# Splitting the PSUM evacuation of the first-pass PE transposes into two pieces

A Trainium2 kernel in raw Bass for eight cores, reviewed for correctness before it was run.

## The reference

~~~python
import jax, jax.numpy as jnp
from jax import lax
import numpy as np
D_MODEL = 1024
BATCH = 8
SEQ = 2048
DEPTH = 1
DEC_BATCH = 128
DEC_SEQ = 8
PAST_LEN = 16384
PAGE_SIZE = 128
D_CONV = D_MODEL
CONV_WIDTH = 3
POOL_WINDOWS = (2, 4, 8, 16)
N_POOL_GROUPS = len(POOL_WINDOWS)
D_POOL = D_MODEL
POOL_GROUP = D_POOL // N_POOL_GROUPS
POOL_BUF = max(POOL_WINDOWS) - 1
D_FF = 4 * D_MODEL
D_IN_ALL = 3 * D_CONV + D_POOL + 2 * D_MODEL
EPS = 1e-6
kernel_name = "gated_conv_pool_hybrid_step"
def rmsnorm(x, g):
    xf = x.astype(jnp.float32)
    r = lax.rsqrt(jnp.mean(xf * xf, axis=-1, keepdims=True) + EPS)
    return (xf * r * g.astype(jnp.float32)).astype(x.dtype)
def short_gated_conv(xv, b, c, buf, w_conv):
    T = xv.shape[1]
    z = c * xv
    zc = jnp.concatenate([buf.astype(z.dtype), z], axis=1)
    y = zc[:, 0:T] * w_conv[0]
    for k in range(1, CONV_WIDTH):
        y = y + zc[:, k:k + T] * w_conv[k]
    return b * y, zc[:, -(CONV_WIDTH - 1):]
def multiscale_pool(u, buf, start_pos, w_pool_group, pool_scale):
    Bsz, T, _ = u.shape
    uc = jnp.concatenate([buf.astype(u.dtype), u], axis=1)
    cs = jnp.cumsum(uc.astype(jnp.float32), axis=1)
    cs = jnp.concatenate([jnp.zeros((Bsz, 1, D_POOL), jnp.float32), cs], axis=1)
    pos = start_pos + jnp.arange(T, dtype=jnp.int32)
    uf = u.astype(jnp.float32)
    off = POOL_BUF + 1
    groups = []
    for gi, w in enumerate(POOL_WINDOWS):
        sl = slice(gi * POOL_GROUP, (gi + 1) * POOL_GROUP)
        win_sum = cs[:, off:off + T, sl] - cs[:, off - w:off - w + T, sl]
        count = jnp.minimum(w, pos + 1).astype(jnp.float32)[None, :, None]
        groups.append(win_sum / count - uf[:, :, sl])
    pooled = jnp.stack(groups, axis=2)
    y = jnp.einsum('btgi,gio->btgo', pooled, w_pool_group.astype(jnp.float32))
    y = y.reshape(Bsz, T, D_POOL) * pool_scale.astype(jnp.float32)
    return y.astype(u.dtype), uc[:, -POOL_BUF:]
def layer(x, conv_buf, pool_buf, start_pos, g_pre_mix, w_in, b_gate, w_conv, w_out_conv,
          w_pool_group, pool_scale, w_o, g_post_mix, g_pre_mlp, w_up, w_down, g_post_mlp):
    h = rmsnorm(x, g_pre_mix)
    p = h @ w_in
    o = 0
    xv = p[..., o:o + D_CONV]; o += D_CONV
    bg = p[..., o:o + D_CONV]; o += D_CONV
    cg = p[..., o:o + D_CONV]; o += D_CONV
    u = p[..., o:o + D_POOL]; o += D_POOL
    gate_pre = p[..., o:o + 2 * D_MODEL]
    ya, conv_new = short_gated_conv(xv, bg, cg, conv_buf, w_conv)
    ya = ya @ w_out_conv
    yb, pool_new = multiscale_pool(u, pool_buf, start_pos, w_pool_group, pool_scale)
    gates = jax.nn.sigmoid((gate_pre + b_gate).astype(jnp.float32)).astype(x.dtype)
    merged = gates[..., :D_MODEL] * ya + gates[..., D_MODEL:] * yb
    x = x + rmsnorm(merged @ w_o, g_post_mix)
    h2 = rmsnorm(x, g_pre_mlp)
    f = jnp.square(jax.nn.relu(h2 @ w_up)) @ w_down
    x = x + rmsnorm(f, g_post_mlp)
    return x, conv_new, pool_new
def setup_inputs(seed: int = 0) -> dict:
    key = jax.random.key(seed)
    ks = jax.random.split(key, 16)
    n = jax.random.normal
    f32 = jnp.float32
    return {
        "x_prompt": n(ks[0], (BATCH, SEQ, D_MODEL), f32),
        "x_sample": n(ks[1], (DEC_BATCH, DEC_SEQ, D_MODEL), f32),
        "state_conv": n(ks[2], (DEPTH, DEC_BATCH, CONV_WIDTH - 1, D_CONV), f32),
        "state_pool": n(ks[3], (DEPTH, DEC_BATCH, POOL_BUF, D_POOL), f32),
        "g_pre_mix": 1.0 + 0.05 * n(ks[4], (DEPTH, D_MODEL), f32),
        "w_in": n(ks[5], (DEPTH, D_MODEL, D_IN_ALL), f32) * D_MODEL ** -0.5,
        "b_gate": 0.1 * n(ks[6], (DEPTH, 2 * D_MODEL), f32),
        "w_conv": n(ks[7], (DEPTH, CONV_WIDTH, D_CONV), f32) * CONV_WIDTH ** -0.5,
        "w_out_conv": n(ks[8], (DEPTH, D_CONV, D_MODEL), f32) * D_CONV ** -0.5,
        "w_pool_group": n(ks[9], (DEPTH, N_POOL_GROUPS, POOL_GROUP, POOL_GROUP), f32) * POOL_GROUP ** -0.5,
        "pool_scale": 1.0 + 0.05 * n(ks[10], (DEPTH, D_POOL), f32),
        "w_o": n(ks[11], (DEPTH, D_MODEL, D_MODEL), f32) * D_MODEL ** -0.5,
        "g_post_mix": 1.0 + 0.05 * n(ks[12], (DEPTH, D_MODEL), f32),
        "g_pre_mlp": 1.0 + 0.05 * n(ks[13], (DEPTH, D_MODEL), f32),
        "w_up": n(ks[14], (DEPTH, D_MODEL, D_FF), f32) * D_MODEL ** -0.5,
        "w_down": n(ks[15], (DEPTH, D_FF, D_MODEL), f32) * D_FF ** -0.5,
        "g_post_mlp": 1.0 + 0.05 * n(jax.random.fold_in(key, 99), (DEPTH, D_MODEL), f32),
    }
def reference(x_prompt, x_sample, state_conv, state_pool, g_pre_mix, w_in, b_gate, w_conv,
              w_out_conv, w_pool_group, pool_scale, w_o, g_post_mix, g_pre_mlp, w_up, w_down,
              g_post_mlp):
    yp, ys = x_prompt, x_sample
    nb_p = x_prompt.shape[0]
    conv_p, pool_p, conv_s, pool_s = [], [], [], []
    for l in range(DEPTH):
        params = (g_pre_mix[l], w_in[l], b_gate[l], w_conv[l], w_out_conv[l], w_pool_group[l],
                  pool_scale[l], w_o[l], g_post_mix[l], g_pre_mlp[l], w_up[l], w_down[l],
                  g_post_mlp[l])
        zero_conv = jnp.zeros((nb_p, CONV_WIDTH - 1, D_CONV), x_prompt.dtype)
        zero_pool = jnp.zeros((nb_p, POOL_BUF, D_POOL), x_prompt.dtype)
        yp, cp, pp = layer(yp, zero_conv, zero_pool, 0, *params)
        ys, cs_, ps = layer(ys, state_conv[l], state_pool[l], PAST_LEN, *params)
        conv_p.append(cp); pool_p.append(pp); conv_s.append(cs_); pool_s.append(ps)
    new_conv_prompt = jnp.stack(conv_p, axis=0)
    new_pool_prompt = jnp.stack(pool_p, axis=0)
    new_conv_sample = jnp.stack(conv_s, axis=0)
    new_pool_sample = jnp.stack(pool_s, axis=0)
    return (yp, ys, new_conv_prompt, new_pool_prompt, new_conv_sample, new_pool_sample)
~~~

## The kernel before

This version passed the check below.

Parts that the change does not touch are left out, as marked.

~~~python
import numpy as np
from contextlib import ExitStack
import concourse.bass as bass
import concourse.mybir as mybir
from concourse.bass_utils import run_bass_kernel_spmd
F32 = mybir.dt.float32
BF16 = mybir.dt.bfloat16
ALU = mybir.AluOpType
AF = mybir.ActivationFunctionType
SZ = {F32: 4, BF16: 2}
D = 1024
KC = 8
DFF = 4096
EPS = 1e-6
NCORES = 8
POOL_W = (2, 4, 8, 16)
def _prod(xs):
    r = 1
    for x in xs:
        r *= int(x)
    return r
class _Op:
    __slots__ = ("eng", "fn", "deps", "signal", "pos", "dma", "name", "sig", "wait_val")
    def __init__(self, eng, fn, name):
        self.eng = eng
        self.fn = fn
        self.deps = set()
        self.signal = True
        self.pos = None
        self.dma = None
# ... lines 31 to 33 left out
class Prog:
    ENG = ("pe", "act", "dve", "pool", "sp")
# ... lines 36 to 78 left out
    def _acc1(self, op, key, lo, hi, p0, p1, is_write):
# ... lines 80 to 96 left out
        self.recs[key] = new
    def add(self, eng, fn, reads=(), writes=(), signal=True, name="", dma=None):
        op = _Op(eng, fn, name)
        op.signal = signal
        op.dma = dma
        for ap in reads:
# ... lines 103 to 109 left out
    def dma(self, q, out, in_, semkey, name="", is_output=False, deps=(), **kw):
# ... lines 111 to 117 left out
        return op
    def mm(self, out, lhsT, rhs, start, stop, signal=None):
        sig = stop if signal is None else signal
        return self.add("pe", lambda e: e.matmul(out, lhsT, rhs, start=start, stop=stop),
                        reads=[lhsT, rhs], writes=[out], signal=sig, name="mm")
    def tr(self, out, in_, ident, signal=True):
        return self.add("pe", lambda e: e.transpose(out, in_, ident), reads=[in_, ident], writes=[out],
                        signal=signal, name="tr")
    def act(self, out, in_, func, bias=None, scale=None, accum_out=None, name="act"):
        kw = {}
# ... lines 128 to 133 left out
        rd = [in_] + [x for x in (bias, scale) if x is not None and not isinstance(x, (int, float))]
        wr = [out] + ([accum_out] if accum_out is not None else [])
        return self.add("act", lambda e: e.activation(out, in_, func, **kw), reads=rd, writes=wr, name=name)
    def tt(self, eng, out, in0, in1, op, name="tt"):
        return self.add(eng, lambda e: e.tensor_tensor(out, in0, in1, op), reads=[in0, in1], writes=[out], name=name)
    def ts(self, eng, out, in0, s1, s2, op0, op1=None, name="ts"):
# ... lines 140 to 143 left out
    def stt(self, eng, out, in0, scalar, in1, op0, op1, name="stt"):
        rd = [in0, in1] + ([scalar] if not isinstance(scalar, (int, float)) else [])
        return self.add(eng, lambda e: e.scalar_tensor_tensor(out, in0, scalar, in1, op0, op1),
                        reads=rd, writes=[out], name=name)
# ... lines 148 to 153 left out
    def emit(self, stack):
        nc = self.nc
        sems = {}
        for e in ("pe", "act", "dve", "pool"):
            sems[e] = stack.enter_context(nc.semaphore("s_" + e))
        for k in self.dma_cnt:
            sems[("dma", k)] = stack.enter_context(nc.semaphore("d_" + str(k)))
# ... lines 161 to 163 left out
        for e in self.ENG:
            c = 0
            for op in self.streams[e]:
                if op.dma is None and op.fn is not None and op.signal:
                    c += 1
                    op.sig = c
            nxt = None
            for op in reversed(self.streams[e]):
                if op.dma is None and op.fn is not None:
                    if op.signal:
                        nxt = op.sig
                    op.wait_val = nxt
        nwait = 0
        for e in self.ENG:
            eng = self.engs[e]
            waited = {}
            for op in self.streams[e]:
                need = {}
                for d in op.deps:
                    if d.dma is not None:
                        key = ("dma", d.dma[0])
                        val = d.dma[1]
                    else:
                        if d.eng == "pe" and e == "pe":
                            continue
# ... lines 189 to 199 left out
                if op.fn is not None:
                    ins = op.fn(eng)
                    if op.dma is not None:
                        ins.then_inc(sems[("dma", op.dma[0])], 16)
                    elif op.signal:
                        ins.then_inc(sems[e], 1)
        return nwait
# ... lines 207 to 220 left out
NTILE_A = 8
NTILE_B = 9
NFIRST = 12
JORDER = (0, 1, 2, 3, 4, 5, 6, 7)
class Ring:
# ... lines 226 to 234 left out
    def pump(self):
        while self.nxt < min(len(self.plan), self.limit) and self.spare:
            s = self.spare.pop(0)
            key = self.plan[self.nxt]
            assert key not in self.slot, key
# ... lines 240 to 249 left out
    def free(self, key):
        self.spare.append(self.slot.pop(key))
        self.pump()
class Banks:
# ... lines 254 to 272 left out
def build_program():
    nc = bass.Bass("TRN2", target_bir_lowering=False)
    P = Prog(nc)
    NP = 1024
    NSEQ = 16
    TMAX = NP + 128
    def din(name, shape):
        return nc.dram_tensor(name, list(shape), F32, kind="ExternalInput").ap()
    def dout(name, shape):
        return nc.dram_tensor(name, list(shape), F32, kind="ExternalOutput").ap()
    x_p = din("x_p", [2 * NP, D])
    x_s = din("x_s", [128, D])
    xbT = din("xbT", [128, KC, TMAX])
    scT = din("scT", [128, KC, 32])
    spT = din("spT", [128, KC, 240])
    cst = din("cst", [128, 64])
    g_pre_mlp = din("g_pre_mlp", [D])
# ... lines 290 to 298 left out
    y_s = dout("y_s", [128, D])
    ncpT = dout("ncpT", [128, KC, 2])
    nppT = dout("nppT", [128, KC, 15])
    ncsT = dout("ncsT", [128, KC, 32])
    npsT = dout("npsT", [128, KC, 240])
    r_dr = nc.dram_tensor("r_dr", [NTILE_B, 128], F32, kind="Internal").ap()
    wd_bf = nc.dram_tensor("wd_bf", [32, 128, 1024], BF16, kind="Internal").ap()
    stack = ExitStack()
    with stack:
        A_ACT = 0
        A_AP = 1 * KC * TMAX * 2
        A_PL = 2 * KC * TMAX * 2
        A_MG = 3 * KC * TMAX * 2
        A_X1 = 32 * TMAX * 2
        A_H = A_X1 + NTILE_B * 4096
        A_END = A_H + KC * TMAX * 2
        AR = stack.enter_context(nc.sbuf_tensor("AR", [128, A_END // 2], BF16))
        NSLOT = 22
        WS = stack.enter_context(nc.sbuf_tensor("WS", [128, NSLOT * 1024], BF16))
        WPG = stack.enter_context(nc.sbuf_tensor("WPG", [128, 4, 2, 256], BF16))
        TM = stack.enter_context(nc.sbuf_tensor("TM", [128, 20608 // 2], BF16))
        GBC = stack.enter_context(nc.sbuf_tensor("GBC", [128, 2, D], F32))
        IDB = stack.enter_context(nc.sbuf_tensor("IDB", [128, 128], BF16))
        IDF = stack.enter_context(nc.sbuf_tensor("IDF", [128, 128], F32))
        CS = stack.enter_context(nc.sbuf_tensor("CS", [128, 66], F32))
        STT_ = stack.enter_context(nc.sbuf_tensor("STAT", [128, 64], F32))
        RC = stack.enter_context(nc.sbuf_tensor("RC", [128, 64], F32))
        ZST = stack.enter_context(nc.sbuf_tensor("ZST", [128, KC, 2], F32))
        UST = stack.enter_context(nc.sbuf_tensor("UST", [128, KC, 15], F32))
        FAC = stack.enter_context(nc.sbuf_tensor("FAC", [128, 5, 16], F32))
        PS = stack.enter_context(nc.psum_tensor("PS", [128, 8, 512], F32))
        hT = _view(AR, A_H, BF16, [KC, TMAX])
        ApT = _view(AR, A_AP, BF16, [KC, TMAX])
        plT = _view(AR, A_PL, BF16, [KC, TMAX])
        mgT = _view(AR, A_MG, BF16, [KC, TMAX])
        actT = _view(AR, A_ACT, BF16, [32, TMAX])
        x1 = _view(AR, A_X1, F32, [NTILE_B, D])
        def tmv(off, dt, shape):
            return _view(TM, off, dt, shape)
        ZC = [_view(AR, i * 4104, F32, [1026]) for i in range(2)]
        UC = [_view(AR, 8208 + i * 4156, F32, [1039]) for i in range(2)]
        ZSX = [_view(AR, 16520 + i * 640, F32, [16, 10]) for i in range(2)]
        XV = [tmv(i * 2048, F32, [512]) for i in range(2)]
        TCV = [tmv(4096 + i * 2048, F32, [512]) for i in range(2)]
        PB = tmv(8192, F32, [527])
        QB = tmv(10304, F32, [527])
        SG = [tmv(12416 + i * 2048, F32, [512]) for i in range(4)]
        TMPC = _view(AR, 17800, F32, [16])
        S0 = A_X1 + 5 * 4096
        SPT = _view(AR, S0, F32, [KC, 16, 15])
        SCT = _view(AR, S0 + 7680, F32, [KC, 32])
        ZSO = _view(AR, S0 + 8704, F32, [KC, 32])
        USX = [_view(AR, S0 + 9728 + i * 1472, F32, [16, 23]) for i in range(2)]
        PSX = _view(AR, S0 + 12672, F32, [16, 23])
        QSX = _view(AR, S0 + 14144, F32, [16, 23])
        XT = [tmv(i * 4096, F32, [D]) for i in range(2)]
        XNA = [_view(AR, A_PL + i * 2048, BF16, [D]) for i in range(4)]
        GPM = _view(AR, A_PL + 8192, F32, [D])
        JUNK3 = tmv(8192, BF16, [D])
        XN0 = [_view(AR, A_MG + i * 2048, BF16, [D]) for i in range(2)]
        JUNK = tmv(12288, BF16, [D])
        RL = [tmv(14336 + i * 2048, F32, [512]) for i in range(3)]
        F0 = [tmv(8192 + i * 2048, F32, [512]) for i in range(5)]
        JNK5 = tmv(18432, BF16, [D])
        XQ = [tmv(i * 4096, F32, [D]) for i in range(2)]
        RB = _view(AR, A_X1 + 8 * 4096, F32, [D])
        Y1 = [tmv(16384, F32, [512]), tmv(0, F32, [512])]
        C_GPM = 0
        C_GPL = 8
        C_BG = 16
        C_WC = 32
        C_PS = 56
        def cs(col, n=1):
            return CS[:, col:col + n]
        stat_ctr = [0]
        def stat():
# ... lines 375 to 383 left out
        def mean_sq(out_junk, src):
            i, ss = stat()
            P.act(out_junk, src, AF.Square, scale=1.0 / 32.0, accum_out=ss, name="sq")
            return i, ss
        def rstd(ss, bias=None):
            P.act(ss, ss, AF.Sqrt, bias=cs(64) if bias is None else bias, name="sqrt")
            P.add("dve", lambda e: e.reciprocal(ss, ss), reads=[ss], writes=[ss], name="rstd")
        conv_of = {}
        gates = {}
        def load(key, dst, slot):
            kind = key[1]
            if kind == "in":
                src = w_in[key[2]]
            elif kind == "oc":
                src = w_oc[key[2]]
            elif kind == "o":
                src = w_o[key[2]]
            elif kind == "up":
                src = w_up[key[2]]
            else:
                src = wd_bf[key[2]]
            deps = [conv_of[key[2] // 4]] if kind == "dn" else []
            deps += gates.get(key, [])
            P.dma("pool", dst, src, "w%d" % slot, name="wload", deps=deps)
        plan = []
        for ps_i in range(2):
            for j in JORDER:
                plan += [(ps_i, "in", q * 8 + j) for q in (0, 2, 1, 3)]
            for m in JORDER:
                plan += [(ps_i, "in", 32 + m), (ps_i, "in", 40 + m), (ps_i, "oc", m)]
            plan += [(ps_i, "o", i) for i in range(8)]
            plan += [(ps_i, "up", f) for f in range(32)]
            plan += [(ps_i, "dn", q) for q in range(16)]
            plan += [(ps_i, "dn", 16 + q) for q in range(16)]
            plan += [(ps_i + 10, "dn", q) for q in range(16)]
        W = Ring(P, WS, NSLOT, plan, load)
        def wd_conv(c):
            conv_of[c] = P.dma("pool", wd_bf[4 * c:4 * c + 4].rearrange("u p f -> (u p) f"),
                               w_dn[4 * c:4 * c + 4].rearrange("u p f -> (u p) f"), "wdc%d" % c, name="wdconv")
        def xload(i, q):
            P.dma(q, x1[:, i, :], x_p[i * 128:(i + 1) * 128, :], ("x%d" if q == "sp" else "xp%d") % i, name="xload")
        def wload(n):
            W.limit += n
            W.pump()
        xload(0, "sp")
        P.dma("act", CS[:, 0:64], cst[:, :], "const")
        xload(1, "pool")
        wload(1)
        P.memset("pool", CS[:, 64:66], EPS)
        P.memset("pool", RC[:, :], 1.0)
        P.memset("pool", IDF[:, :], 0.0)
        P.add("pool", lambda e: e.affine_select(out=IDF[:, :], in_=IDF[:, :], compare_op=ALU.not_equal,
                                                fill=1.0, base=0, pattern=[[-1, 128]], channel_multiplier=1),
              reads=[IDF[:, :]], writes=[IDF[:, :]], name="ident")
        P.act(cs(65), cs(64), AF.Sqrt, name="warm")
        P.copy("dve", IDB[:, :], IDF[:, :])
        for i in range(2, NTILE_A):
            xload(i, "pool")
            wload(1)
        wload(len(plan))
        P.add("pool", lambda e: e.iota(FAC[:, 4, :], pattern=[[1, 16]], base=1, channel_multiplier=0,
                                       allow_small_or_imprecise_dtypes=True),
              writes=[FAC[:, 4, :]], name="iota")
        def late_consts():
            for g, w in enumerate(POOL_W):
                P.ts("dve", FAC[:, g, :], FAC[:, 4, :], float(w), None, ALU.min)
                P.add("dve", lambda e, g=g: e.reciprocal(FAC[:, g, :], FAC[:, g, :]),
                      reads=[FAC[:, g, :]], writes=[FAC[:, g, :]], name="recip")
                P.ts("dve", FAC[:, g, :], FAC[:, g, :], float(w), None, ALU.mult)
                P.ts("dve", cs(C_PS + 2 * g, 2), cs(C_PS + 2 * g, 2), 1.0 / w, None, ALU.mult)
        def transposes(xn, dst, col0, gcol):
            b = banks.one()
            pb = PS[:, b, :].bitcast(BF16)
            for k in range(KC):
                P.tr(pb[:, k * 128:(k + 1) * 128], xn[:, k * 128:(k + 1) * 128], IDB[:, :], signal=(k == KC - 1))
            gb = bass.AP(CS, gcol, [[66, 128], [1, KC], [0, 128]])
            P.tt("dve", dst[:, :, col0:col0 + 128], pb.rearrange("p (k t) -> p k t", t=128), gb, ALU.mult,
                 name="evacT")
            banks.give(b)
        def lhs_mm(b, key, jcols, src, c0, n, poff=0):
            w = W.lhs(key)
            for k in range(KC):
                P.mm(PS[:, b, poff:poff + n], w[:, k, :], src[:, k, c0:c0 + n], start=(k == 0), stop=(k == KC - 1))
        for ps_i in range(2):
            last = ps_i == 1
            NT = NTILE_B if last else NTILE_A
            tgs = [(0, 512, "p"), (512, 512, "p")] + ([(NP, 128, "s")] if last else [])
            tin = [x_p[ps_i * NP + i * 128:ps_i * NP + (i + 1) * 128, :] for i in range(8)] + [x_s[:, :]]
            tout = [y_p[ps_i * NP + i * 128:ps_i * NP + (i + 1) * 128, :] for i in range(8)] + [y_s[:, :]]
            pend = []
            def flush():
                while pend:
                    pend.pop(0)()
            def seg_head(j, seg, bx, bc, late=None):
                c0, n, kind = seg
                xv = XV[rot("xv", 2)]
                tcv = TCV[rot("tcv", 2)]
                if kind == "p":
                    zc = ZC[JORDER.index(j) % 2]
                    if c0 == 0:
                        if last:
                            P.copy("dve", zc[:, 0:2], ZST[:, j, :])
                        else:
                            P.memset("dve", zc[:, 0:2], 0.0)
                    zs = lambda a, n=n: zc[:, c0 + a:c0 + a + n]
                    sh = lambda ap: ap
                else:
                    zc = ZSX[JORDER.index(j) % 2]
                    P.copy("dve", zc[:, :, 0:2], SCT[:, j, :].rearrange("p (s t) -> p s t", t=2))
                    zs = lambda a: zc[:, :, a:a + 8]
                    sh = lambda ap: ap.rearrange("p (s t) -> p s t", t=8)
                xv_, tcv_ = sh(xv[:, 0:n]), sh(tcv[:, 0:n])
                P.act(xv_, sh(PS[:, bx, 0:n]), AF.Identity, name="xv")
                P.tt("dve", zs(2), sh(PS[:, bc, 0:n]), xv_, ALU.mult, name="z")
                banks.give(bx, bc)
                def cv0():
                    P.act(tcv_, zs(0), AF.Identity, scale=cs(C_WC + j), name="cv0")
                if late is None:
                    cv0()
                else:
                    late.append(cv0)
                return zc, zs, sh, tcv_
            def seg_conv(j, st):
                zc, zs, sh, tcv_ = st
                P.stt("dve", tcv_, zs(1), cs(C_WC + 8 + j), tcv_, ALU.mult, ALU.add, name="cv1")
                P.stt("dve", tcv_, zs(2), cs(C_WC + 16 + j), tcv_, ALU.mult, ALU.add, name="cv2")
            def seg_tail(j, seg, bb, st):
                seg_conv(j, st)
                seg_gate(j, seg, bb, st)
            def seg_gate(j, seg, bb, st):
                c0, n, kind = seg
                zc, zs, sh, tcv_ = st
                P.tt("dve", sh(ApT[:, j, c0:c0 + n]), sh(PS[:, bb, 0:n]), tcv_, ALU.mult, name="Ap")
                banks.give(bb)
                if kind == "s":
                    P.copy("dve", ZSO[:, j, :].rearrange("p (s t) -> p s t", t=2), zc[:, :, 8:10])
                elif c0 == 512:
                    P.copy("dve", ZST[:, j, :], zc[:, 1024:1026])
            def u_head(j, seg, bu):
                c0, n, kind = seg
                if kind == "p":
                    uc = UC[JORDER.index(j) % 2]
                    if c0 == 0:
                        if last:
                            P.copy("dve", uc[:, 0:15], UST[:, j, :])
                        else:
                            P.memset("dve", uc[:, 0:15], 0.0)
                    P.act(uc[:, 15 + c0:15 + c0 + n], PS[:, bu, 0:n], AF.Identity, name="u")
                else:
                    uc = USX[JORDER.index(j) % 2]
                    P.copy("pool", uc[:, :, 0:15], SPT[:, j, :, :])
# ... lines 535 to 537 left out
            def u_tail(j, seg, uc):
                c0, n, kind = seg
                g = j // 2
                w = POOL_W[g]
                if kind == "p":
                    eng = "dve"
                    u = lambda a, b: uc[:, c0 + a:c0 + b]
                    p_ = lambda a, b: PB[:, a:b]
                    q_ = lambda a, b: QB[:, a:b]
                    E = 15 + n
                    outv = plT[:, j, c0:c0 + n]
                else:
                    eng = "pool"
                    u = lambda a, b: uc[:, :, a:b]
                    p_ = lambda a, b: PSX[:, :, a:b]
                    q_ = lambda a, b: QSX[:, :, a:b]
                    E = 23
                    outv = plT[:, j, c0:c0 + n].rearrange("p (s t) -> p s t", t=8)
                if w == 2:
                    P.tt(eng, outv, u(14, E - 1), u(15, E), ALU.subtract, name="pool2")
                else:
                    P.tt(eng, p_(1, E), u(1, E), u(0, E - 1), ALU.add, name="s2")
                    P.tt(eng, q_(3, E), p_(3, E), p_(1, E - 2), ALU.add, name="s4")
                    sw = q_
                    if w >= 8:
                        P.tt(eng, p_(7, E), q_(7, E), q_(3, E - 4), ALU.add, name="s8")
                        sw = p_
                    if w >= 16:
                        P.tt(eng, q_(15, E), p_(15, E), p_(7, E - 8), ALU.add, name="s16")
                        sw = q_
                    P.stt("dve", outv, u(15, E), -float(w), sw(15, E), ALU.mult, ALU.add, name="pooled")
                if kind == "p" and c0 == 0 and not last:
                    if w == 2:
                        P.memset("dve", plT[:, j, 0:1], 0.0)
                    else:
                        nf = w - 1
                        P.tt("dve", TMPC[:, 0:nf], sw(15, 15 + nf), FAC[:, g, 0:nf], ALU.mult)
                        P.stt("dve", plT[:, j, 0:nf], uc[:, 15:15 + nf], -float(w), TMPC[:, 0:nf],
                              ALU.mult, ALU.add)
                if kind == "p" and c0 == 512:
                    P.copy("act", UST[:, j, :], uc[:, 1024:1039])
                if kind == "s":
                    P.copy("act", SPT[:, j, :, :], uc[:, :, 8:23])
            def seg_post(j, seg, bx, bc, bb, bu):
                st = seg_head(j, seg, bx, bc)
                uc = u_head(j, seg, bu) if bu is not None else None
                if j != JORDER[-1] or seg[0] == 0:
                    flush()
                seg_tail(j, seg, bb, st)
                if uc is not None:
                    pend.append(lambda: u_tail(j, seg, uc))
            if last:
                P.dma("sp", SPT[:, :, :, :], spT.rearrange("p k (s t) -> p k s t", t=15), "spt")
                P.dma("sp", SCT[:, :, :], scT[:, :, :], "sct")
            for ji, j in enumerate(JORDER):
                keys = [(ps_i, "in", q * 8 + j) for q in range(4)]
                if ps_i == 0 and ji == 0:
                    prepped = {}
                    def prep(i):
                        _, ss = mean_sq(JUNK, x1[:, i, :])
                        rstd(ss)
                        xn = XN0[i % 2]
                        P.ts("dve", xn, x1[:, i, :], ss, None, ALU.mult, name="xn")
                        prepped[i] = xn
                    def spin(n):
                        b = banks.one()
                        for _ in range(n):
                            P.mm(PS[:, b, 0:128], IDB[:, :], IDB[:, :], start=True, stop=True, signal=False)
                        P.mm(PS[:, b, 0:128], IDB[:, :], IDB[:, :], start=True, stop=True)
                        banks.give(b)
                    def hT_of(i):
                        transposes(prepped.pop(i), hT, i * 128, C_GPM)
                    j1 = JORDER[1]
                    keys1 = [(ps_i, "in", q * 8 + j1) for q in range(4)]
                    acc = {}
                    def part(i, q):
                        if (i // 4, q) not in acc:
                            acc[(i // 4, q)] = banks.one()
                        lhs_mm(acc[(i // 4, q)], keys[q], None, hT, i * 128, 128, poff=(i % 4) * 128)
                    def whole(key, c0):
                        b = banks.one()
                        lhs_mm(b, key, None, hT, c0, 512)
                        return b
                    XV0, BG0, CG0, U0 = range(4)
                    prep(0)
                    prep(1)
                    spin(48)
                    hT_of(0)
                    spin(8)
                    hT_of(1)
                    prep(2)
                    spin(12)
                    part(0, XV0)
                    spin(12)
                    part(1, XV0)
                    part(0, CG0)
                    part(1, CG0)
                    hT_of(2)
                    prep(3)
                    spin(20)
                    part(2, XV0)
                    part(2, CG0)
                    hT_of(3)
                    prep(4)
                    for i in range(3):
                        part(i, BG0)
                    for q in (XV0, CG0, BG0):
                        part(3, q)
                    late = []
                    st = seg_head(j, tgs[0], acc[(0, XV0)], acc[(0, CG0)], late)
                    hT_of(4)
                    prep(5)
                    bu = whole(keys[U0], 0)
                    late.pop()()
                    uc = u_head(j, tgs[0], bu)
                    for q in (XV0, CG0, BG0):
                        part(4, q)
                    bx = whole(keys1[XV0], 0)
                    seg_conv(j, st)
                    hT_of(5)
                    prep(6)
                    seg_gate(j, tgs[0], acc[(0, BG0)], st)
                    bc = whole(keys1[CG0], 0)
                    for q in (XV0, CG0, BG0):
                        part(5, q)
                    u_tail(j, tgs[0], uc)
                    prep(7)
                    hT_of(6)
                    st1 = seg_head(j1, tgs[0], bx, bc)
                    bb = whole(keys1[BG0], 0)
                    hT_of(7)
                    for q in (XV0, CG0, BG0):
                        part(6, q)
                    seg_tail(j1, tgs[0], bb, st1)
                    for q in (XV0, CG0, BG0):
                        part(7, q)
                    st = seg_head(j, tgs[1], acc[(1, XV0)], acc[(1, CG0)])
                    uc1 = u_head(j1, tgs[0], whole(keys1[U0], 0))
                    seg_tail(j, tgs[1], acc[(1, BG0)], st)
                    u_tail(j1, tgs[0], uc1)
                    uc = u_head(j, tgs[1], whole(keys[U0], 512))
                    pend.append(lambda j=j, uc=uc: u_tail(j, tgs[1], uc))
                    pend.append(late_consts)
                    P.dma("pool", WPG[:, :, :, :], w_pg[:, :, :, :], "wpg")
                    P.dma("pool", GBC[:, 0, :], bass.AP(g_post_mix.tensor, 0, [[0, 128], [1, D]]), "gbc0")
                    P.dma("pool", GBC[:, 1, :], bass.AP(g_post_mlp.tensor, 0, [[0, 128], [1, D]]), "gbc1")
                else:
                    for seg in (tgs[1:] if ps_i == 0 and ji == 1 else tgs):
                        c0, n, kind = seg
                        bs = []
                        for q in (0, 2, 1, 3):
                            b = banks.one()
                            lhs_mm(b, keys[q], None, hT, c0, n)
                            bs.append(b)
                        seg_post(j, seg, *bs)
# ... lines 693 to 698 left out
            def s2_unit(mi, seg):
# ... lines 700 to 703 left out
                b1, b2 = banks.one(), banks.one()
                lhs_mm(b1, kc_, None, hT, c0, n)
                lhs_mm(b2, kp_, None, hT, c0, n)
                s1, s2 = SG[2 * rot("sg", 2)][:, 0:n], None
                s2 = SG[2 * ((ctr["sg"] - 1) % 2) + 1][:, 0:n]
# ... lines 709 to 713 left out
                for c in range(2):
                    P.mm(PS[:, bB, 0:n], WPG[:, g, c, (m % 2) * 128:(m % 2 + 1) * 128],
                         plT[:, 2 * g + c, c0:c0 + n], start=(c == 0), stop=(c == 1))
                P.tt("dve", s1, PS[:, bA, 0:n], s1, ALU.mult, name="mA")
                P.stt("dve", s2, PS[:, bB, 0:n], cs(C_PS + m), s2, ALU.mult, ALU.mult, name="mB")
                banks.give(bA, bB)
                P.tt("dve", mgT[:, m, c0:c0 + n], s1, s2, ALU.add, name="merge")
            def s2_done(mi):
                for k_ in s2_keys(JORDER[mi]):
# ... lines 723 to 739 left out
                if mi == 5:
                    P.dma("sp", GPM, bass.AP(g_pre_mlp.tensor, 0, [[0, 128], [1, D]]), "gpm", name="gpm")
            for mi in range(6):
                for seg in tgs:
# ... lines 744 to 751 left out
            def s4_unit(f, seg):
                c0, n, kind = seg
                b = banks.one()
                lhs_mm(b, (ps_i, "up", f), None, hT, c0, n)
                up_q.append((f, c0, n, b))
            def s4_post():
                while up_q:
                    f, c0, n, b = up_q.pop(0)
                    rl = RL[rot("rl", 3)][:, 0:n]
                    P.act(rl, PS[:, b, 0:n], AF.Relu, name="relu")
                    banks.give(b)
                    P.tt("dve", actT[:, f, c0:c0 + n], rl, rl, ALU.mult, name="sqr")
            nxt = {}
            mixb = {}
# ... lines 766 to 782 left out
            def s3_mix(i, roots):
                b = mixb[i]
                c = s3_cols(i)
                pm = bass.AP(PS, b * 512, [[4096, 128], [1, D]])
                P.act(JUNK3, pm, AF.Square, scale=1.0 / 32.0, accum_out=STT_[:, c:c + 1], name="sq")
                rstd(STT_[:, c:c + roots])
                xt = XT[i % 2]
                P.stt("dve", xt, pm, STT_[:, c:c + 1], GBC[:, 0, :], ALU.mult, ALU.mult, name="mixn")
                banks.give(b, b + 1)
                P.tt("pool", x1[:, i, :], x1[:, i, :], xt, ALU.add, name="x1")
            def s3_sq(h):
                c = s3_cols(h + 2) + 1
# ... lines 795 to 798 left out
            def s3_xnT(h):
                c = s3_cols(h + 2) + 1
                xn = XNA[h % 4]
                P.stt("dve", xn, x1[:, h, :], STT_[:, c:c + 1], GPM, ALU.mult, ALU.mult, name="xn")
                return P.dma("sp", hT[:, :, h * 128:(h + 1) * 128], xn, "tr%d" % h, name="h2T", transpose=True)
            def s4_first(f):
                s4_unit(f, tgs[0])
# ... lines 806 to 829 left out
            for i in range(4, NT):
                s3_mm(i)
                s3_mix(i, 2 if i >= 6 else 1)
                if i >= 5:
                    s3_sq(i - 1)
# ... lines 835 to 860 left out
            if not last:
                nx_tin = [x_p[NP + i * 128:NP + (i + 1) * 128, :] for i in range(8)] + [x_s[:, :]]
                for (a, n) in ((0, 512), (512, 512), (1024, 128)):
                    P.dma("pool", hT[:, :, a:a + n], xbT[:, :, a:a + n], "xbt%d" % a, name="xbT")
                def st_load(i):
                    P.dma("sp", XQ[i % 2], nx_tin[i], "xq%d" % (i % 2), name="xstat")
# ... lines 867 to 870 left out
                def st_row(i0, n):
# ... lines 872 to 875 left out
                    for a in range(i0, i0 + n, 4):
                        m = min(4, i0 + n - a) * 128
                        c = a % 8 * 128
                        P.dma("sp", RB[:, c:c + m], bass.AP(r_dr.tensor, a * 128, [[0, 128], [1, m]]), "rr%d" % a,
                              name="rrow", deps=w)
                def st_scale(a, n):
                    c = a % 1024
                    for k in range(KC):
                        P.stt("dve", hT[:, k, a:a + n], hT[:, k, a:a + n], cs(C_GPM + k), RB[:, c:c + n],
                              ALU.mult, ALU.mult, name="hsc")
                for i in range(NTILE_B):
                    at(2 + 3 * i, st_load, i)
# ... lines 888 to 894 left out
            def tick():
                for f in steps.pop(unit[0], ()):
                    f()
                unit[0] += 1
            if not last:
                groups = [([4, 5, 6, 7], [(0, 0), (1, 0)]), ([0, 1, 2, 3], [(1, 0), (0, 10)])]
            else:
                groups = [([4, 5, 6, 7, 8], [(0, 0), (1, 0)]), ([0, 1, 2, 3], [(1, 0), (0, 10)])]
            for gi, (G, halves) in enumerate(groups):
                ssA = {}
                for hi, (nh, v) in enumerate(halves):
# ... lines 906 to 909 left out
                    def mm2(i, q, sig):
                        w = W.rhs(keys[q])
                        for kk in range(2):
                            P.mm(PS[:, bk[i], :], actT[:, q * 2 + kk, i * 128:(i + 1) * 128], w[:, kk, :],
                                 start=(q == 0 and kk == 0), stop=(q == 15 and kk == 1),
                                 signal=(kk == 1 and (sig or q == 15)))
                    a0, a1 = (1 - nh) * 512, nh * 512
                    y1 = Y1[ps_i]
# ... lines 918 to 921 left out
                    def times_g(out, pm, col, after):
                        n = out.shape[-1]
                        P.tt("dve", out, pm, GBC[:, 1, col:col + n], ALU.mult, name="fg").deps.add(after)
                    def post0(i):
                        pm = PS[:, bk[i], :]
# ... lines 927 to 931 left out
                    def residual(i, col, f, r, n=512):
                        P.stt("dve", x1[:, i, col:col + n], f, r, x1[:, i, col:col + n], ALU.mult, ALU.add, name="y")
                    def store(i, col, n, q):
                        P.dma(q, tout[i][:, col:col + n], x1[:, i, col:col + n], "yo%d_%d" % (i, col), name="ystore",
                              is_output=True)
                    def post1(i):
                        pm = PS[:, bk[i], :]
                        _, ss = square(pm, 512)
                        rstd(ss, ssA[i])
                        P.stt("dve", y1, pm, ss, GBC[:, 1, a1:a1 + 512], ALU.mult, ALU.mult, name="mlpn1")
                        banks.give(bk[i])
                        residual(i, a0, F0[G.index(i)], ss)
                        P.tt("dve", x1[:, i, a1:a1 + 512], x1[:, i, a1:a1 + 512], y1, ALU.add, name="y1")
                        store(i, 0, 1024, "sp")
                    def last_tile(i):
                        b = (bk[i], banks.one())
                        ss = ssA[i]
                        for h, (o, n) in enumerate(((0, 384), (384, 128))):
# ... lines 950 to 956 left out
                            if h == 0:
                                op, sh = square(pm, n)
                                P.tt("dve", ss, ss, sh, ALU.add, name="ssa")
                                times_g(y1[:, 0:n], pm, a1, op)
                            else:
                                op, sh = square(pm, n)
                                P.act(sh, sh, AF.Sqrt, bias=ss, name="sqrt")
# ... lines 964 to 969 left out
                        banks.give(*b)
                    post = post0 if hi == 0 else post1
                    if final:
                        for i in G[:-1]:
# ... lines 974 to 976 left out
                        last_tile(G[-1])
                    else:
                        for q in range(16):
                            tick()
# ... lines 981 to 989 left out
_NC_CACHE = {}
def kernel(**inputs):
# ... lines 992 to 1033 left out
    R = res.results
# ... lines 1035 to 1046 left out
~~~

## The change

The first four token tiles sit on the start-up path: x is normalised, transposed on the PE, scaled by the pre-mix gain on the Vector engine and only then used by the input projections. `transposes` gains a `pieces` argument so that a tile is evacuated in two groups of four chunks, each group with its own PE signal. The Vector engine can begin on chunks 0–3 while the PE produces chunks 4–7, and the projection matmuls can start on the early chunks of `hT` sooner. Later tiles keep the single evacuation.

~~~diff
--- before.py
+++ after.py
@@ -450,16 +450,19 @@
                 P.add("dve", lambda e, g=g: e.reciprocal(FAC[:, g, :], FAC[:, g, :]),
                       reads=[FAC[:, g, :]], writes=[FAC[:, g, :]], name="recip")
                 P.ts("dve", FAC[:, g, :], FAC[:, g, :], float(w), None, ALU.mult)
                 P.ts("dve", cs(C_PS + 2 * g, 2), cs(C_PS + 2 * g, 2), 1.0 / w, None, ALU.mult)
-        def transposes(xn, dst, col0, gcol):
+        def transposes(xn, dst, col0, gcol, pieces=1):
             b = banks.one()
             pb = PS[:, b, :].bitcast(BF16)
+            step = KC // pieces
             for k in range(KC):
-                P.tr(pb[:, k * 128:(k + 1) * 128], xn[:, k * 128:(k + 1) * 128], IDB[:, :], signal=(k == KC - 1))
-            gb = bass.AP(CS, gcol, [[66, 128], [1, KC], [0, 128]])
-            P.tt("dve", dst[:, :, col0:col0 + 128], pb.rearrange("p (k t) -> p k t", t=128), gb, ALU.mult,
-                 name="evacT")
+                P.tr(pb[:, k * 128:(k + 1) * 128], xn[:, k * 128:(k + 1) * 128], IDB[:, :],
+                     signal=(k % step == step - 1))
+            for k in range(0, KC, step):
+                gb = bass.AP(CS, gcol + k, [[66, 128], [1, step], [0, 128]])
+                P.tt("dve", dst[:, k:k + step, col0:col0 + 128],
+                     pb[:, k * 128:(k + step) * 128].rearrange("p (k t) -> p k t", t=128), gb, ALU.mult, name="evacT")
             banks.give(b)
         def lhs_mm(b, key, jcols, src, c0, n, poff=0):
             w = W.lhs(key)
             for k in range(KC):
@@ -605,9 +608,9 @@
                             P.mm(PS[:, b, 0:128], IDB[:, :], IDB[:, :], start=True, stop=True, signal=False)
                         P.mm(PS[:, b, 0:128], IDB[:, :], IDB[:, :], start=True, stop=True)
                         banks.give(b)
                     def hT_of(i):
-                        transposes(prepped.pop(i), hT, i * 128, C_GPM)
+                        transposes(prepped.pop(i), hT, i * 128, C_GPM, 2 if i < 4 else 1)
                     j1 = JORDER[1]
                     keys1 = [(ps_i, "in", q * 8 + j1) for q in range(4)]
                     acc = {}
                     def part(i, q):
~~~

## The check

The check is the build for the chip, then a run in the instruction-level simulator with its race detector on. The run must end, and the outputs must be finite and agree with the reference within bounds. The ways it can end:

A. it passes
B. a data race: two accesses to the same memory (SBUF, PSUM or DRAM) that nothing orders, a PSUM bank conflict among them
C. a semaphore race: a wait that different increments can meet, or an increment or clear that is not ordered with a wait and can change what the wait sees
D. deadlock or hang: instructions wait on each other for ever, whether the build finds the cycle, the simulator stops, or the run times out
E. NaN or inf turns up in an output or on the way
F. wrong values: finite, but they differ from the reference by more than the check allows
G. a read of memory that was never written or still holds another tile's data, or an access out of bounds
H. the build refuses the kernel: no space, an operand or instruction that the hardware rules do not allow, or a check of the builder such as low-precision accumulation
I. the chip stops the program with an error

## The review, before the run

**Changed code with numbers.** For `pieces=2`, `step = 4`. The PE signals at k=3 and k=7 through `signal=(k % step == step - 1)`. For `pieces=1`, `step = 8` and only k=7 signals, as before. The evacuations read `pb[:, 0:512]` and `pb[:, 512:1024]` and write `dst[:, 0:4, ...]` and `dst[:, 4:8, ...]`. Together they cover the same 1024 bf16 values as the old single instruction.

**Indices and layout: safe.** `bass.AP(CS, gcol + k, [[66, 128], [1, step], [0, 128]])` has row pitch 66, matching `CS`. It reads gain columns 0–3 and then 4–7. All three operands have shape [128, 4, 128].

**Semaphore counts: safe.** `emit` recounts `op.sig` from the stream. It assigns `wait_val` from the next signalling op, so transposes 0–2 resolve to the k=3 signal and 4–6 to k=7. The extra increments are counted automatically.

**Deadlock: unlikely.** Dependencies follow program order, and all eight transposes are added before either evacuation. No backward edge is created.

**`hT` consumers: safe.** `lhs_mm` reads `src[:, k, c0:c0 + n]`. Chunk k then depends on the evacuation that wrote it.

**Numerics and written bits: safe.** The same products are formed. Bf16 transposes overwrite and never accumulate.

**PSUM bank: least trusted.** All eight transposes write one bank, `b = banks.one()`. Each chunk is 256 bytes per partition, so chunks 0–3 occupy bytes 0–1023 and chunks 4–7 bytes 1024–2047, on all 128 partitions. Before the change the one evacuation read the whole bank, so it waited for k=7 and the PE had left the bank.

Now the first evacuation reads only bytes 0–1023. If the tracker compares byte ranges, as `_acc1(self, op, key, lo, hi, p0, p1, is_write)` suggests, it depends on transposes 0–3 only and waits for the k=3 signal. Transposes 4–7 have no dependency on that read and follow at once on the PE. A 512-element PSUM read costs roughly 120+512 Vector cycles, about 0.66 µs. Four 128-column transposes take a few hundred nanoseconds. PE writes and Vector reads would then share a bank and all four quadrants.

The Trainium skill's PSUM page says that different addresses in one bank and quadrant still collide; disjoint columns are no protection.

**Bank reuse has the same weakness.** After `banks.give(b)`, a later `part(0, ...)` or `spin` may write fp32 columns 0–127, which are bytes 0–511. By byte range that write waits for the first evacuation only, while the second may still be reading bytes 1024–2047. Previously the single full-bank read covered both.

**What other code says about ordering.** `times_g` ends in `.deps.add(after)`, which makes the Vector read of `pm` follow the ACT square of the same bank. The tracker therefore does not order two PSUM readers, and the kernel handles that conflict by hand. `last_tile` takes a second bank, `b = (bk[i], banks.one())`, for its 384/128 split. The new split has neither a second bank nor a manual edge.

**What could save it.** The range computation is not shown. If it rounds PSUM accesses to 2 KiB, the first evacuation already depends on k=7, and reuse waits for both reads. The change would then be safe, though the k=3 signal would gain nothing. That signal suggests the first half is expected to run early.

**Other buffers: unchanged.** `XN0[i % 2]` is still read by the transposes, and its next writer is ordered by range. `prepped`, `acc` and the weight ring are untouched. SBUF use does not grow.

Chances: A 0.33, B 0.61, C 0.01, D 0.01, E 0.005, F 0.015, G 0.01, H 0.005, I 0.005.

Forecast: B

## The result

The version failed with a data race.

~~~text
PsumBankConflict: PSUM bank conflict (core 0): DVE READ(PS) and the earlier PE WRITE(PS) both use PSUM bank 1, partitions 0-31, and nothing orders them: the earlier instruction is PE instruction #57 and engine DVE is only synchronized with PE instructions through #53. Two engines may not access one 2048-byte PSUM bank within the same 32-partition quadrant at the same time, reads included and whether or not their bytes overlap (here partitions 0-127 on PE and 0-127 on DVE): the bank is one single-ported RAM per partition and the hardware does not arbitrate. On trn2 the NEFF runs to completion and NRT reports TRAINIUM_NC_ERROR_TYPE_PSUM_COLLISION (NRT_EXEC_COMPLETED_WITH_ERR, code 1004), a colliding read can return corrupted data and a colliding Activation or DVE write is mostly dropped; measured for every pairing of a PE write, an Activation read or write and a DVE read or write in one block, clean across quadrants and across banks. Order the two with a semaphore wait, or put them on different banks. (neuron-cc's scheduler fences such pairs, in a pass concourse does not run; Tile serializes the accesses to each PSUM bank.)
Prior Instruction I-101 :  PE Matmult out=[dt.bfloat16@PS_set+1920:[[8192, 128], [1, 128]]] in=[dt.bfloat16@IDB_set:[[128, 128], [1, 128]], dt.bfloat16@AR_set+28544:[[64512, 128], [1, 128]]] start_tensor_calc=True stop_tensor_calc=True is_transpose=True tile_size=(128, 128) tile_position=(0, 0)  update:S[s_pe]++1
Current Instruction I-7821 : DVE TensorTensor out=[dt.bfloat16@AR_set+55296:[[64512, 128], [1152, 4], [1, 128]]] in=[dt.bfloat16@PS_set+1024:[[8192, 128], [1, 512]], dt.float32@CS_set:[[66, 128], [1, 4], [0, 128]]] op=AluOpType.mult  update:S[s_dve]++1
~~~

## The repair

A later version passed the same check. Against the failing version:

~~~diff
--- before.py
+++ after.py
@@ -446,29 +446,29 @@
               writes=[FAC[:, 4, :]], name="iota")
         def late_consts():
             for g, w in enumerate(POOL_W):
                 P.ts("dve", FAC[:, g, :], FAC[:, 4, :], float(w), None, ALU.min)
                 P.add("dve", lambda e, g=g: e.reciprocal(FAC[:, g, :], FAC[:, g, :]),
                       reads=[FAC[:, g, :]], writes=[FAC[:, g, :]], name="recip")
                 P.ts("dve", FAC[:, g, :], FAC[:, g, :], float(w), None, ALU.mult)
                 P.ts("dve", cs(C_PS + 2 * g, 2), cs(C_PS + 2 * g, 2), 1.0 / w, None, ALU.mult)
         def transposes(xn, dst, col0, gcol, pieces=1):
-            b = banks.one()
-            pb = PS[:, b, :].bitcast(BF16)
             step = KC // pieces
-            for k in range(KC):
-                P.tr(pb[:, k * 128:(k + 1) * 128], xn[:, k * 128:(k + 1) * 128], IDB[:, :],
-                     signal=(k % step == step - 1))
-            for k in range(0, KC, step):
-                gb = bass.AP(CS, gcol + k, [[66, 128], [1, step], [0, 128]])
-                P.tt("dve", dst[:, k:k + step, col0:col0 + 128],
-                     pb[:, k * 128:(k + step) * 128].rearrange("p (k t) -> p k t", t=128), gb, ALU.mult, name="evacT")
-            banks.give(b)
+            bs = [banks.one() for _ in range(pieces)]
+            for p, b in enumerate(bs):
+                pb = PS[:, b, :].bitcast(BF16)
+                for k in range(step):
+                    c = (p * step + k) * 128
+                    P.tr(pb[:, k * 128:(k + 1) * 128], xn[:, c:c + 128], IDB[:, :], signal=(k == step - 1))
+                gb = bass.AP(CS, gcol + p * step, [[66, 128], [1, step], [0, 128]])
+                P.tt("dve", dst[:, p * step:(p + 1) * step, col0:col0 + 128],
+                     pb[:, 0:step * 128].rearrange("p (k t) -> p k t", t=128), gb, ALU.mult, name="evacT")
+            banks.give(*bs)
         def lhs_mm(b, key, jcols, src, c0, n, poff=0):
             w = W.lhs(key)
             for k in range(KC):
                 P.mm(PS[:, b, poff:poff + n], w[:, k, :], src[:, k, c0:c0 + n], start=(k == 0), stop=(k == KC - 1))
         for ps_i in range(2):
             last = ps_i == 1
             NT = NTILE_B if last else NTILE_A
             tgs = [(0, 512, "p"), (512, 512, "p")] + ([(NP, 128, "s")] if last else [])
             tin = [x_p[ps_i * NP + i * 128:ps_i * NP + (i + 1) * 128, :] for i in range(8)] + [x_s[:, :]]
~~~

## Why

**The lines.** With `pieces=2`, `step = 4`. All eight transposes still write one bank from `b = banks.one()`, while the first evacuation reads only `pb[:, k * 128:(k + step) * 128]` with k=0, that is bytes 0–1023 of the bank. The dependency tracker attached that read to the transposes that wrote those bytes. The new signal at k=3, from `signal=(k % step == step - 1)`, lets the Vector engine start at that point. Nothing makes it wait for transposes 4–7, which write bytes 1024–2047 of the same bank.

**Counting the message out.** `spin(48)` puts 48 matmuls plus one signalling matmul on the PE: #1–#49. `hT_of(0)` follows with eight transposes, #50–#57. So #53 is k=3 and #57 is k=7. "Only synchronized with PE instructions through #53" is therefore the k=3 signal.

The addresses agree:

- The prior instruction writes `PS_set+1920`. Bank 1 starts at bf16 element 1024, and 1920 = 1024 + 7·128, so k=7.
- Its input `AR_set+28544` is 27648 + 896. `XN0[0]` starts at `A_MG` = 55296 bytes, which is element 27648, so this is again chunk 7.
- The current instruction reads 512 elements from `PS_set+1024`, the first piece. It writes `AR_set+55296`, which is `A_H`/2, so `hT` chunk 0, token column 0.

Tile 0's first evacuation and tile 0's last transpose are the pair the message names. Both use partitions 0–127, hence all four quadrants.

**Why the older form was ordered.** One evacuation read all 2048 bytes, so it depended on k=7, by which time the PE had finished with the bank for that tile.

**What the repair does.** `bs = [banks.one() for _ in range(pieces)]` gives each piece its own bank. Each group of four transposes goes to offsets `pb[:, k * 128:(k + 1) * 128]` of that bank, with k restarting at 0. The first evacuation reads a bank whose only PE writes for this tile are the four it waits for. Transposes 4–7 proceed in another bank. This removes the sharing itself and keeps the early start; it does not merely silence the check.

`banks.give(*bs)` follows from having two banks. `signal=(k == step - 1)` signals at the same transposes as before. Placing the `P.tt` inside the piece loop leaves each engine's own order unchanged. Rewriting `gcol + k` as `gcol + p * step` gives the same gain columns. These do not cure the fault by themselves.

**A second exposure.** In the failing version the second evacuation reads bytes 1024–2047. A later narrow user of that bank, such as a `part` at `poff` 0 or a `spin`, first writes bytes 0–511 and overlaps only the first evacuation. By the same byte-range rule it would not wait for the second. After the repair every evacuation in `transposes` reads from byte 0, which overlaps such a first write. Whether the failing version would have hit this is not run: the check stopped earlier, and the order in which `Banks` hands banks out is left out.

**Not settled.** The body of `_acc1` is left out. The message shows only that, for this pair, it did not widen the dependency to the whole bank. A manual dependency from the first evacuation to transpose 7 would also order this pair, at the cost of the early start (not run).

## On a chip

It could do real harm. The Trainium skill's PSUM page reports that a TensorE write overlapping a VectorE read in one bank and quadrant raises `PSUM_COLLISION` (status 1004), even on disjoint columns, and can return wrong read data. The code lets the two proceed at once, but whether they overlap in time on a given chip run is not shown.

## The review in hindsight

The review was right, and on the right pair. The deciding step was to ask which transposes the narrower read still depends on: "it depends on transposes 0–3 only and waits for the k=3 signal". It then applied the bank-and-quadrant rule instead of the byte rule to transposes 4–7. The message's #53 against #57 is exactly that gap.

The remaining doubt, whether the tracker rounds PSUM to banks, rested on lines that are left out. The visible evidence on it was the `lo, hi` parameters of `_acc1`. The manual edge in `times_g` orders two readers, which a tracker that rounds to banks might leave unordered too, and the second bank in `last_tile` would serve under either rule, so neither settles the rounding. Its note on bank reuse follows from the same rule, but the run stopped before it could show it either way.

## What to carry to other kernels

When one PSUM evacuation is split so that a reader may start before the PE has finished filling the bank, check ordering per bank and 32-partition quadrant, not per byte. A full-bank read can supply an ordering by accident, and a narrower read can lose it under a byte-range tracker. Give each piece its own bank if the early start is wanted. Also check that the bank's next writer is ordered after every earlier reader of the bank on another engine, whether or not their bytes overlap.
